# A change to a kernel

A Trainium2 kernel in raw Bass. Each change is traced through the code before it is run; then its result is given, and at the end why.

## The inputs

From the reference program:

~~~python
D_MODEL = 1024
BATCH = 1
SEQ = 256
DEPTH = 2
DEC_BATCH = 1
DEC_SEQ = 512
PAST_LEN = 128
N_MIXERS = 2
D_FF = 2816
FFN_RESIDUAL_WEIGHT = 0.5
CONV_WIDTH = 31
CONV_HALF = CONV_WIDTH // 2
N_HEADS = 8
QK_NOPE_DIM = 128
QK_ROPE_DIM = 64
V_HEAD_DIM = 128
Q_LORA_RANK = 384
KV_LORA_RANK = 256
ROPE_THETA = 10000.0
Q_BLOCK = 128
NORM_EPS = 1e-6
kernel_name = 'hybrid_conformer_mla_encoder'
_drawn_inputs = setup_inputs
def setup_inputs(seed: int = 0) -> dict:
    key = jax.random.key(seed)
    ks = iter(jax.random.split(key, 64))
    def w(shape, fan_in):
        return jax.random.normal(next(ks), shape, jnp.float32) * fan_in ** -0.5
    def g(n):
        return 1.0 + 0.01 * jax.random.normal(next(ks), (n,), jnp.float32)
    def b(n):
        return 0.01 * jax.random.normal(next(ks), (n,), jnp.float32)
    p = {}
    p['x_prompt'] = jax.random.normal(next(ks), (BATCH, SEQ, D_MODEL), jnp.float32)
    p['x_sample'] = jax.random.normal(next(ks), (DEC_BATCH, DEC_SEQ, D_MODEL), jnp.float32)
    def add_ffn(prefix):
        p[prefix + '_pre_g'] = g(D_MODEL)
        p[prefix + '_w_gate'] = w((D_MODEL, D_FF), D_MODEL)
        p[prefix + '_w_up'] = w((D_MODEL, D_FF), D_MODEL)
        p[prefix + '_w_down'] = w((D_FF, D_MODEL), D_FF)
        p[prefix + '_post_g'] = g(D_MODEL)
    add_ffn('l0_ffn1')
    p['l0_mix_pre_g'] = g(D_MODEL)
    p['l0_conv_w_pw1'] = w((D_MODEL, 2 * D_MODEL), D_MODEL)
    p['l0_conv_b_pw1'] = b(2 * D_MODEL)
    p['l0_conv_w_dw'] = w((CONV_WIDTH, D_MODEL), CONV_WIDTH)
    p['l0_conv_b_dw'] = b(D_MODEL)
    p['l0_conv_ln_g'] = g(D_MODEL)
    p['l0_conv_ln_b'] = b(D_MODEL)
    p['l0_conv_w_pw2'] = w((D_MODEL, D_MODEL), D_MODEL)
    p['l0_conv_b_pw2'] = b(D_MODEL)
    p['l0_mix_post_g'] = g(D_MODEL)
    add_ffn('l0_ffn2')
    add_ffn('l1_ffn1')
    p['l1_mix_pre_g'] = g(D_MODEL)
    p['l1_mla_w_dq'] = w((D_MODEL, Q_LORA_RANK), D_MODEL)
    p['l1_mla_q_norm_g'] = g(Q_LORA_RANK)
    p['l1_mla_w_uq'] = w((Q_LORA_RANK, N_HEADS * (QK_NOPE_DIM + QK_ROPE_DIM)), Q_LORA_RANK)
    p['l1_mla_w_dkv'] = w((D_MODEL, KV_LORA_RANK + QK_ROPE_DIM), D_MODEL)
    p['l1_mla_kv_norm_g'] = g(KV_LORA_RANK)
    p['l1_mla_w_uk'] = w((KV_LORA_RANK, N_HEADS * QK_NOPE_DIM), KV_LORA_RANK)
    p['l1_mla_w_uv'] = w((KV_LORA_RANK, N_HEADS * V_HEAD_DIM), KV_LORA_RANK)
    p['l1_mla_w_o'] = w((N_HEADS * V_HEAD_DIM, D_MODEL), N_HEADS * V_HEAD_DIM)
    p['l1_mix_post_g'] = g(D_MODEL)
    add_ffn('l1_ffn2')
    return p
def setup_inputs(seed=0):
    import zlib
    import numpy as np
    out = dict(_drawn_inputs(seed))
    spreads = {}
    factors = {'l0_ffn1_pre_g': 7.749,
     'l0_ffn1_post_g': 8.0,
     'l0_mix_pre_g': 7.321,
     'l0_conv_b_pw1': 4.33,
     'l0_conv_ln_g': 5.233,
     'l0_conv_ln_b': 4.063,
     'l0_mix_post_g': 7.168,
     'l0_ffn2_pre_g': 8.0,
     'l0_ffn2_post_g': 8.0,
     'l1_ffn1_pre_g': 8.0,
     'l1_ffn1_post_g': 8.0,
     'l1_mix_pre_g': 8.0,
     'l1_mla_q_norm_g': 8.0,
     'l1_mla_kv_norm_g': 8.0,
     'l1_mix_post_g': 64.0,
     'l1_ffn2_pre_g': 64.0,
     'l1_ffn2_post_g': 64.0,
     'l0_conv_b_dw': 4.219,
     'l0_conv_b_pw2': 3.575}
    for name, (base, spread) in spreads.items():
        noise = np.random.default_rng([zlib.crc32(name.encode()), seed]).standard_normal(out[name].shape)
        drawn = base * np.exp(spread * noise) if base else spread * noise
        out[name] = __import__('jax').numpy.asarray(drawn.astype(out[name].dtype))
    for name, factor in factors.items():
        out[name] = (out[name] * factor).astype(out[name].dtype)
    return out
~~~

## The kernel

This version passes the check below. Parts that the changes do not touch are left out, as marked.

~~~python
from contextlib import ExitStack
import concourse.bass as bass
from concourse import mybir
F32 = mybir.dt.float32
F32R = mybir.dt.float32r
I32 = mybir.dt.int32
ALU = mybir.AluOpType
ACT = mybir.ActivationFunctionType
AX_X = mybir.AxisListType.X
P = 128
D_MODEL = 1024
KT = D_MODEL // P
D_FF = 2816
PROMPT, SAMPLE = 256, 512
TOK = PROMPT + SAMPLE
TILES = TOK // P
HALF = TOK // 2
WIDE = 512
EPS = 1e-6
SUBS = ("ffn", "conv", "ffn", "ffn", "mla", "ffn")
CHUNKS = D_FF // P
FFN_BLOCKS = ((0, 4), (4, 2), (6, 4), (10, 4), (14, 4), (18, 4))
PLAIN = 4
# ... lines 24 to 31 stand in the diff
POOLED = [sum(g - 1 for g in POOL_TAPS[:c]) for c in range(CHAINS + 1)]
PAD = TAPS // 2
SEG = PROMPT + 2 * PAD
PADDED = SEG + SAMPLE + 2 * PAD
CONV_OUT = PADDED - 2 * PAD
PART = CONV_OUT // 2
CIN_SLOTS = 4
PHASES = 4
GROUP = P // PHASES
STEPS = 9
SPREAD = STEPS * PHASES
FAR = (PROMPT + 4 * PHASES) // PHASES
# ... lines 44 to 51 stand in the diff
QT, KVT = Q_RANK // P, KV_RANK // P
LAT = QT + KVT + 1
KV_COLS = KV_RANK + ROPE
PAIRS = HEADS // 2
SCALE = float(NOPE + ROPE) ** -0.5
# ... lines 57 to 70 left out
UNIT0, SLOT, LOADED, UNIT, SUM_NO = [], [], [], {}, {}
def place_units():
    for b, kind in enumerate(SUBS):
# ... lines 74 to 111 left out
def row_unit(b, c, h=0):
    if SUBS[b] == "ffn":
        return UNIT["row", b, c // 2 * 2, h]
    return UNIT0[b] + (2 * KT if SUBS[b] == "conv" else 15) + c
# ... lines 116 to 120 left out
VECS = _col
# ... lines 122 to 125 left out
PAIR_OUT = ((2, 2, 0, 1), (4, 5, 1, 0), (5, 6, 0, 0), (6, 7, 1, 1))
# ... lines 127 to 138 left out
class Plan:
# ... lines 140 to 145 left out
        self.up_start, self.up_end, self.out_start, self.out_end = [], [], [], []
        self.freed = {}
        self.clock = 0.0
# ... lines 149 to 151 left out
    def split(self):
        return TASKS[self.task][1] if self.task < len(TASKS) else UNITS
    def add(self, us, *step):
        self.steps.append(step)
        self.clock += us
# ... lines 157 to 159 left out
    def weights(self, ahead=7.0, until=None):
# ... lines 161 to 176 left out
def plan():
    s = Plan()
    def up(b, c, half, middle=()):
        q = s.q[b, c, half]
        s.weights(until=column_unit(b, c) + 1)
# ... lines 182 to 190 left out
        for c, half in order:
            s.q[b, c, half] = len(s.q)
    def down(b, n, t, h, j):
        c0, nc = blocks(b)[n]
# ... lines 195 to 197 left out
        s.weights(until=row_unit(b, c0 + nc - 1, h))
# ... lines 199 to 260 left out
    def convolution(b):
        dve = pool = s.clock
        at_d, at_p, inputs = [0, 0], [0, 0], [0]
        added = {}
        def splits(**until):
# ... lines 266 to 278 stand in the diff
                    at_p[:] = c + 1, 0
        def dve_until(clock):
            nonlocal dve
            while dve < clock and at_d[0] < inputs[0]:
                c, j = at_d
                if j < DVE_TAPS[c]:
                    s.add(0, "chain", c, j)
                    dve += 1.1
                    at_d[1] += 1
                else:
                    pool_until(dve)
                    if c not in added:
                        pool_until(1e9 if dve + 1.9 > clock else pool + 1e-9)
                        if c not in added:
                            dve = min(pool, clock)
                            continue
                    dve = max(dve, added[c]) + 1.3
                    s.add(0, "convolved", c)
                    at_d[:] = c + 1, 0
            dve = max(dve, clock)
        def on_dve(us, *step):
            nonlocal dve
            s.add(0, *step)
            dve += us
        def item(c, half):
# ... lines 304 to 337 stand in the diff
            pool_until(dve + 4)
            dve_until(dve + 2)
    def opening(b, order):
        for i, (c, half) in enumerate(order):
# ... lines 342 to 359 left out
    for b, kind in enumerate(SUBS):
# ... lines 361 to 409 left out
        else:
# ... lines 411 to 480 left out
            s.weights(until=row_unit(b, 3))
            for t in range(TILES):
                for h in range(2):
                    down(b, 0, t, h, 2 * t + h)
            s.weights(until=row_unit(b, 7))
            last_down(b)
# ... lines 487 to 493 stand in the diff
        def sbuf(name, shape, dt=F32):
            size = 4
            for n in shape[1:]:
                size *= n
            spot[name] = place[0]
            place[0] += (size + 31) // 32 * 32
            return nc.alloc_sbuf_tensor_at(name, shape, dt, offset=spot[name])
        def over(name, shape, offset, dt=F32):
            return nc.alloc_sbuf_tensor_at(name, shape, dt, offset=offset)
        def sem(name):
            return ctx.enter_context(nc.semaphore(name))
        x = sbuf("x", [P, TILES, D_MODEL])
        xn = sbuf("xn", [P, 2, KT, TOK], F32R)
# ... lines 507 to 517 left out
        rope = sbuf("rope", [P, TILES, 2, ROPE])
# ... lines 519 to 522 left out
        spare = (place[0] + 31) // 32 * 32
        room = nc.sbuf_usable_end - spare
# ... lines 525 to 533 left out
        assert room >= block_bytes + 3 * HALF * 4, room
        y_gained = over("y_gained", [P, D_MODEL], spot["xn"])
        cin = over("cin", [P, CIN_SLOTS, D_MODEL], spot["y"])
        co = over("co", [P, KT, TOK], spot["hid"])
        pacc = over("pacc", [P, 2, CONV_OUT], spare)
# ... lines 539 to 545 stand in the diff
        zs = over("zs", [P, 2, KT, P], spare + 2 * D_MODEL * 4)
        lat_tok = over("lat_tok", [P, TILES, Q_RANK + KV_RANK], spare)
        lat = over("lat", [P, 2, LAT, TOK], spot["y"], F32R)
        lat_g = over("lat_g", [P, Q_RANK + KV_RANK], spot["hid"] + 4 * TOK * 4)
        qn = over("qn", [P, 2, 2, TOK], spot["hid"] + 4 * TOK * 4, F32R)
        keys = over("keys", [P, TILES + 2, P], spot["hid"] + 4 * TOK * 4 + 2 * TOK * 4)
        kn = over("kn", [P, 2, 2, TOK], spot["w_hi"] + 4 * D_MODEL * 4, F32R)
        val = over("val", [P, 2, 2, TILES, VDIM], spot["w_stage"] + 4 * D_MODEL * 4, F32R)
        qr7 = [over("qr7_hi", [P, TOK], spot["g_pre"], F32R), over("qr7_lo", [P, TOK], spot["junk"], F32R)]
        probs = over("probs", [P, 3, SAMPLE], spare)
        pt = [[over("pt0_hi", [P, KEYS, 2 * P], spot["w_hi"] + 7 * D_MODEL * 4, F32R),
# ... lines 557 to 563 stand in the diff
        vec_loaded, ident_loaded, rope_loaded = sem("vec_loaded"), sem("ident_loaded"), sem("rope_loaded")
        pre_loaded, post_loaded, lat_g_loaded = sem("pre_loaded"), sem("post_loaded"), sem("lat_g_loaded")
        w_loaded = [sem(f"w_loaded{s}") for s in range(RING)]
        w_rounded, w_split = sem("w_rounded"), sem("w_split")
        up_full, act_done, prod_done, h_hi, up_done = (
            sem(n) for n in ("up_full", "act_done", "prod_done", "h_hi", "up_done"))
        out_full, y_done, y_sq, y_gain, x_done, x_sq = (
            sem(n) for n in ("out_full", "y_done", "y_sq", "y_gain", "x_done", "x_sq"))
        xn_ready, turn_full, turn_hi, turn_done = (
            sem(n) for n in ("xn_ready", "turn_full", "turn_hi", "turn_done"))
        newton = sem("newton")
        pair_full, pair_first, pair_sum, gate_done, pair_prod, pair_hi, pair_done = (sem(n) for n in (
            "pair_full", "pair_first", "pair_sum", "gate_done", "pair_prod", "pair_hi", "pair_done"))
# ... lines 577 to 585 stand in the diff
            sem(n) for n in ("lat_full", "lat_sq", "rope_part", "lat_done"))
        lat_turn_full, lat_hi, lat_turned = sem("lat_turn_full"), sem("lat_hi"), sem("lat_turned")
        blanks = sem("blanks")
        rq_full, rq_done, rq_turn_full, qr_hi, qr_done = (
            sem(n) for n in ("rq_full", "rq_done", "rq_turn_full", "qr_hi", "qr_done"))
        proj_full, proj_hi, proj_done = sem("proj_full"), sem("proj_hi"), sem("proj_done")
        s_full, s_max, s_nmax, s_exp, s_inv, p_done = (
            sem(n) for n in ("s_full", "s_max", "s_nmax", "s_exp", "s_inv", "p_done"))
        pt_full, pt_hi, pt_done = sem("pt_full"), sem("pt_hi"), sem("pt_done")
        pv_full, o_hi, o_done, stored = sem("pv_full"), sem("o_hi"), sem("o_done"), sem("stored")
# ... lines 596 to 601 left out
        def v(name, k):
            return vec[:, VEC[name] + k:VEC[name] + k + 1]
# ... lines 604 to 612 left out
        def sum_parts(b, i, part):
# ... lines 614 to 616 left out
            one, op, two = {1: ("21", ALU.add, "22"), 2: (1, ALU.subtract, "11"), 3: ("11", ALU.subtract, "21"),
# ... lines 618 to 632 left out
        def wait_free(engine, u):
# ... lines 634 to 636 left out
            if what == "up":
                engine.wait_ge(up_full, n)
# ... lines 639 to 661 left out
        def tap_in(c, j):
            return cin[:, c % CIN_SLOTS, j:j + CONV_OUT]
        def halves(t):
            return t.rearrange("p (a n) -> p a n", a=2)
        def taps_sum():
            return ps[:, 4:6, 0:PART]
        def phases(c):
            return cin[:, c % CIN_SLOTS, 0:PHASES * IN_N].rearrange("p (j n) -> p j n", j=PHASES)
        def sums_out(c):
# ... lines 671 to 676 stand in the diff
        LN_BANKS = (0, 2, 6)
        block = ctx.enter_context(nc.Block())
        @block.sync
        def _(sp):
            def row(to, n, loaded):
                sp.dma_start(to, rows[n:n + 1, :].broadcast_to([P, D_MODEL])).then_inc(loaded, 16)
            def load(u):
# ... lines 684 to 709 stand in the diff
            load_x(1)
            load_x(2)
            load(0)
# ... lines 713 to 721 left out
            sp.dma_start(vec[:, :], vectors).then_inc(vec_loaded, 16)
            sp.dma_start(rope[:, :, :, :], rope_in).then_inc(rope_loaded, 16)
            load(6)
            load(7)
            for u in [i for i in range(RING, UNITS) if LOADED[i]]:
                for b, kind in enumerate(SUBS):
# ... lines 728 to 730 left out
                    if u == middle and b > 0:
                        sp.wait_ge(y_gain, TILES * b)
                        row(g_post[:, :], POST_ROW + b, post_loaded)
                    if u == middle and kind != "mla" and b + 1 < len(SUBS):
                        sp.wait_ge(xn_ready, TILES * (b + 1))
# ... lines 736 to 742 stand in the diff
                if u == UNIT0[4] + LATENT_W:
                    sp.wait_ge(out_full, work.out_end[3])
                    sp.dma_start(lat_g[:, 0:Q_RANK], rows[Q_ROW:Q_ROW + 1, 0:Q_RANK].broadcast_to([P, Q_RANK])
                                 ).then_inc(lat_g_loaded, 16)
                    sp.dma_start(lat_g[:, Q_RANK:], rows[KV_ROW:KV_ROW + 1, 0:KV_RANK].broadcast_to([P, KV_RANK])
                                 ).then_inc(lat_g_loaded, 16)
                wait_free(sp, u)
# ... lines 750 to 764 stand in the diff
                sp.wait_ge(x_done, norm_no(5, t) + 1)
                sp.dma_start(y_out[toks(t), :], x[:, t, :]).then_inc(stored, 16)
            for h in range(2):
                sp.wait_ge(x_done, norm_no(5, TILES - 1) + 1 + h)
                sp.dma_start(y_out[toks(TILES - 1), half_row(h)], x[:, TILES - 1, half_row(h)]).then_inc(stored, 16)
            sp.wait_ge(stored, 16 * (TILES + 1))
# ... lines 771 to 844 left out
        def _(pe):
# ... lines 846 to 889 left out
            def down(b, n, t, h, j, d):
                c0, nc_ = blocks(b)[n]
# ... lines 892 to 901 left out
                else:
                    pe.wait_ge(o_done, 3 * (c0 + nc_ - 1) + t // 2 + 1)
# ... lines 904 to 912 left out
                for k in range(nc_):
                    if SUBS[b] == "ffn" and t in (0, 3) and h == 0:
                        if n == 0:
                            pe.wait_ge(up_done, work.q[b, k, t // 3] + 1)
                        elif k % 2 == 0:
                            pe.wait_ge(pair_done, 4 * (work.pairs[b, c0 + k, 1] // 2) + (3 if t == 0 else 4))
# ... lines 919 to 924 left out
            def turn(b, t):
                no = norm_no(b, t)
                pe.wait_ge(xn_ready, no + 1)
                for i in range(2):
                    if t in (2, 4) and b > 0:
                        pe.wait_ge(y_done, work.out_end[b - 1] - (2 if t == 2 else 0))
# ... lines 931 to 935 left out
                        mm = pe.transpose(ps[:, turn_bank(t) + i, k * P:(k + 1) * P],
                                          y[:, t, (4 * i + k) * P:(4 * i + k + 1) * P], ident[:, :])
                    mm.then_inc(turn_full, 1)
# ... lines 939 to 953 stand in the diff
                if t == 0:
                    pe.wait_ge(up_done, work.q[1, KT - 1, 1] + 1)
                    pe.wait_ge(conv_done, CHAINS)
# ... lines 957 to 966 stand in the diff
                        out, src = out[0:NEAR, :], co[:, k, 2 * t * PHASE_TOK:2 * t * PHASE_TOK + NEAR]
                    else:
                        src = co[:, k, (t - 2) * PHASE_TOK + NEAR:(t - 1) * PHASE_TOK]
# ... lines 970 to 979 left out
            def latent(which, t, i):
                pe.wait_ge(turn_done, 2 * norm_no(4, t + 1))
                pe.wait_ge(w_split, UNIT0[4] + (3 if which == "q" else 7))
                if i < 4:
                    pe.wait_ge(y_done, work.out_end[3] - 5 + i)
# ... lines 985 to 991 left out
            def lat_turn(which, t):
                pe.wait_ge(lat_done, work.lat[which, t] + 1)
                if t == 0:
                    pe.wait_ge(turn_done, 2 * norm_no(4, 5))
                else:
                    last = {3: ("q", 5), 4: ("kv", 2), 5: ("kv", 3)}.get(t, (which, t - 1)) if which == "kv" else (which, t - 1)
                    pe.wait_ge(lat_turned, work.lat_turn[last] + 1)
                bank, c0 = lat_bank(which, t), 0 if which == "q" else Q_RANK
# ... lines 1000 to 1003 left out
            def rope_q(t):
                pe.wait_ge(lat_turned, work.lat_turn["q", t] + 1)
                pe.wait_ge(w_split, UNIT0[4] + 8)
# ... lines 1007 to 1119 left out
        def _(act):
            def split(u):
# ... lines 1122 to 1127 left out
            def up(b, c, half, part, q):
# ... lines 1129 to 1132 left out
                if SUBS[b] == "conv":
                    if q - work.up_start[b] >= 2:
                        act.wait_ge(up_done, q - 1)
                    act.activation(act_out[:, q % 2, 0:HALF], ps[:, bank + 1, 0:HALF], ACT.Sigmoid,
                                   bias=v("b_pw1", KT + c)).then_inc(act_done, 1)
                else:
                    act.activation(act_out[:, q % 2, 0:HALF], ps[:, bank, 0:HALF], ACT.Silu).then_inc(act_done, 1)
            def take(b, c, half, q):
                c0 = max(s for s, _ in FFN_BLOCKS if s <= c)
# ... lines 1142 to 1144 left out
            def winograd(b, c, g, i, m):
# ... lines 1146 to 1151 left out
                elif i in (2, 4, 5, 6):
                    o = (2, 4, 5, 6).index(i)
                    _, n, chunk, half = PAIR_OUT[o]
# ... lines 1155 to 1157 left out
                    else:
                        act.wait_ge(pair_prod, 4 * no + o + 1)
                        act.activation(hid[:, 0, hid_chunk(c) + chunk, cols(half)], ps[:, PAIR_BANKS[1][i % 3], 0:HALF],
                                       ACT.Copy).then_inc(pair_hi, 1)
            def block_sum(b, n):
                i, part = SUM_STEPS[n]
                if part == "s":
                    act.wait_ge(sum_step, 16 * FFNS.index(b) + n + 1)
                    act.activation(sums[i][:, 0], raw_sums[i][:, 1], ACT.Copy).then_inc(sum_hi, 1)
            def spill(b, t):
                act.wait_ge(xn_ready, norm_no(b, t) + 1)
                act.dma_start(x_kept[toks(t), :], x[:, t, :]).then_inc(spilled, 16)
            def reload(b):
                act.wait_ge(pair_full, 7 * work.pairs[b, CHUNKS - 2, 1] + 4)
                for t in range(TILES):
                    act.dma_start(x[:, t, :], (x_kept if b > 0 else x_in)[toks(t), :]).then_inc(x_loaded[t], 16)
            squares = [(x_loaded[0], 0)]
            def squared(ins, done, n):
                ins.then_inc(done, 1)
                squares[0] = (done, n)
            def square(b, t):
                for h in range(2):
                    act.wait_ge(y_done, work.out_end[b] - 2 * (TILES - t) + h + 1)
                    act.wait_ge(*squares[0])
                    squared(act.activation(junk[:, half_row(h)], y[:, t, half_row(h)], ACT.Square,
                                           scale=square_scale(D_MODEL, factor(b)), accum_out=stat[:, 0, t, h:h + 1]),
# ... lines 1184 to 1198 left out
            def turn(b, t):
                for i in range(2):
                    act.wait_ge(turn_full, 2 * norm_no(b, t) + i + 1)
# ... lines 1202 to 1220 stand in the diff
                    act.wait_ge(ln_back, 2 * t + i + 1)
                    if t >= 2:
                        act.wait_ge(ln_done, 2 * (t - 1))
                    for k in range(4 * i, 4 * i + 4):
                        ins = act.activation(zs[:, t % 2, k, :], ps[:, base + i, k % 4 * P:(k % 4 + 1) * P],
                                             ACT.Silu, bias=v("ln_b", k), scale=v("ln_g", k))
                    ins.then_inc(ln_act, 1)
# ... lines 1228 to 1236 left out
            def lat_turn(which, t):
                k0, bank = 0 if which == "q" else QT, lat_bank(which, t)
                act.wait_ge(lat_turn_full, work.lat_turn[which, t] + 1)
                act.activation(lat[:, 0, k0:k0 + 3, toks(t)], ps[:, bank, 0:3 * P].rearrange(
                    "p (a n) -> p a n", a=3), ACT.Copy).then_inc(lat_hi, 1)
            def rope_turn(t):
                act.wait_ge(rq_turn_full, t + 1)
                for e, (hi, _) in enumerate(rope_places(t)):
                    for to, (p0, n) in hi:
                        ins = act.activation(to, turned_pairs(t, e, p0, n), ACT.Copy)
                ins.then_inc(qr_hi, 1)
            def proj(h, i):
                no, bank = 6 * h + i, 2 + i % 2
                act.wait_ge(proj_full, no + 1)
                if i < 2:
                    to, src = qn[:, h % 2, 0, cols(i)], ps[:, bank, 0:HALF]
                elif i < 4:
                    to, src = kn[:, h % 2, 0, cols(i - 2)], ps[:, bank, 0:HALF]
                else:
                    t0, nt = (0, 4) if i == 4 else (4, 2)
                    to = val[:, h % 2, 0, t0:t0 + nt, :]
                    src = ps[:, bank, 0:nt * P].rearrange("p (a n) -> p a n", a=nt)
                act.activation(to, src, ACT.Copy).then_inc(proj_hi, 1)
            def score(n):
# ... lines 1261 to 1264 left out
                act.activation(probs[:, n % 3, 0:nk], ps[:, n % 2, 0:nk], ACT.Exp, bias=soft[:, 1, n % 3:n % 3 + 1],
                               scale=SCALE, accum_out=soft[:, 2, n % 3:n % 3 + 1]).then_inc(s_exp, 1)
# ... lines 1267 to 1327 left out
        def _(dve):
# ... lines 1329 to 1378 left out
            def take(b, c, half, q):
                c0 = max(s for s, _ in FFN_BLOCKS if s <= c)
# ... lines 1381 to 1386 left out
            def winograd(b, c, g, i, m):
# ... lines 1388 to 1399 left out
                def low(o):
                    if g:
                        _, _, chunk, half = PAIR_OUT[o]
# ... lines 1403 to 1436 left out
            def block_sum(b, n):
# ... lines 1438 to 1447 left out
                out, one, two, op = sum_parts(b, i, part)
# ... lines 1449 to 1476 left out
            def scale(b, t):
# ... lines 1478 to 1481 left out
                dve.wait_ge(x_loaded[t], 16 * (FFNS.index(b) + 2))
                for h in range(2):
                    dve.wait_ge(y_gain, norm_no(b, t) + 1 + h)
# ... lines 1485 to 1505 left out
            def turn(b, t):
                for i in range(2):
                    dve.wait_ge(turn_hi, 2 * norm_no(b, t) + i + 1)
                    dst = [xn[:, j, 4 * i:4 * i + 4, toks(t)] for j in range(2)]
                    dve.tensor_tensor(dst[1], ps[:, turn_bank(t) + i, :].rearrange("p (a n) -> p a n", a=4),
                                      dst[0].bitcast(F32), ALU.subtract).then_inc(turn_done, 1)
# ... lines 1512 to 1518 stand in the diff
                    for f, n in ((0, PAD), (PAD + PROMPT, 2 * PAD), (SEG + PAD + SAMPLE, PAD)):
                        dve.memset(cin[:, slot, f:f + n], 0.0).then_inc(pads, 1)
                near, far = (cin[:, slot, f:f + n].rearrange("p (n i) -> p i n", i=PHASES)
                             for f, n in ((PAD, PROMPT), (SEG + PAD, SAMPLE)))
                gated(c, q, ((near, 0, PHASES, NEAR), (far[:, 0:1, :], PROMPT, 1, P)) if half == 0
                      else ((far[:, 1:, :], 0, PHASES - 1, P),))
            def gated(c, q, parts):
                for to, f, i, n in parts:
                    a, gate = (t[:, f:f + i * n].rearrange("p (i n) -> p i n", i=i)
                               for t in (ps[:, 2 * (q % 2), :], act_out[:, q % 2, :]))
                    ins = dve.scalar_tensor_tensor(to, a, v("b_pw1", c), gate, ALU.add, ALU.mult)
# ... lines 1530 to 1587 stand in the diff
                dve.wait_ge(ln_full, t + 1)
                for i in range(2):
                    dve.bn_stats(bn[:, t, 6 * i:6 * i + 6], ps[:, base + i, :]).then_inc(ln_stat, 1)
# ... lines 1591 to 1601 left out
            def roped(ins):
                parts[0] += 1
                ins.then_inc(rope_part, 1)
            def lat_norm(which, t):
                q, i = which == "q", work.lat[which, t]
                n, which_stat, c0 = Q_RANK if q else KV_RANK, 0 if q else 1, 0 if q else Q_RANK
                two = slice(t, t + 2)
# ... lines 1609 to 1622 left out
                for j in range(2):
                    ins = dve.scalar_tensor_tensor(lat_tok[:, t + j, c0:c0 + n], src[:, j, 0:n], both_c[j][7],
                                                   lat_g[:, c0:c0 + n], ALU.mult, ALU.mult)
                    if not q:
# ... lines 1627 to 1630 left out
                        ins = dve.tensor_tensor(keys[:, t + j, :].rearrange("p (o n) -> p o n", o=2), a, b_, ALU.add)
# ... lines 1632 to 1652 left out
            def rope_turn(t):
                dve.wait_ge(qr_hi, t + 1)
                for e, places in enumerate(rope_places(t)):
                    for (hi, (p0, n)), (lo, _) in zip(*places):
                        ins = dve.tensor_tensor(lo, turned_pairs(t, e, p0, n), hi.bitcast(F32), ALU.subtract)
                ins.then_inc(qr_done, 1)
            def proj(h, i):
                no, bank = 6 * h + i, 2 + i % 2
                dve.wait_ge(proj_hi, no + 1)
                if i < 2:
                    to, src = [qn[:, h % 2, j, cols(i)] for j in range(2)], ps[:, bank, 0:HALF]
                elif i < 4:
                    to, src = [kn[:, h % 2, j, cols(i - 2)] for j in range(2)], ps[:, bank, 0:HALF]
                else:
                    t0, nt = (0, 4) if i == 4 else (4, 2)
                    to = [val[:, h % 2, j, t0:t0 + nt, :] for j in range(2)]
# ... lines 1669 to 1683 left out
            def probs_turn(n):
                nt, j = Q_KEYS[n % 6][1] // P, n // 2
                dve.wait_ge(pt_hi, n + 1)
                to = [pt[j % 2][i][:, 0:nt, n % 2 * P:(n % 2 + 1) * P] for i in range(2)]
                dve.tensor_tensor(to[1], ps[:, 4 + n % 2, 0:nt * P].rearrange("p (a n) -> p a n", a=nt),
                                  to[0].bitcast(F32), ALU.subtract).then_inc(pt_done, 1)
            def value(j):
                q0 = j % 3 * 2 * P
                dve.wait_ge(o_hi, j + 1)
                dve.tensor_tensor(xn[:, 1, j // 3, q0:q0 + 2 * P], ps[:, 6 + j % 2, 0:2 * P],
                                  xn[:, 0, j // 3, q0:q0 + 2 * P].bitcast(F32), ALU.subtract).then_inc(o_done, 1)
            waited = [False, False]
            for kind, *at in work.steps:
# ... lines 1697 to 1722 left out
                elif kind == "glu":
                    glu(*at)
                elif kind == "chain":
# ... lines 1726 to 1733 stand in the diff
                    stats(*at)
                elif kind == "lat_norm":
                    lat_norm(*at)
# ... lines 1737 to 1756 left out
def kernel(**inputs):
# ... lines 1758 to 1776 left out
    for kind, pre in WEIGHT_SETS:
# ... lines 1778 to 1815 left out
    vectors = np.zeros((P, VECS), np.float32)
    def column(name, t):
        t = t.reshape(-1, P).T
        vectors[:, VEC[name]:VEC[name] + t.shape[1]] = t
    for name in ("b_pw1", "b_dw", "ln_g", "ln_b"):
# ... lines 1821 to 1837 stand in the diff
    rows[PW2_ROW] = a["l0_conv_b_pw2"]
    rows[Q_ROW, :Q_RANK] = a["l1_mla_q_norm_g"]
    rows[KV_ROW, :KV_RANK] = a["l1_mla_kv_norm_g"]
    freq = (10000.0 ** (-np.arange(0, ROPE, 2) / ROPE)).astype(np.float32)
    place = np.concatenate([phase_major(np.arange(n)) for n in (PROMPT, SAMPLE)]).astype(np.float32)
    angle = place[:, None] * freq[None, :]
    cos, sin = np.cos(angle), np.sin(angle)
    rope = np.stack([np.concatenate([cos, cos], 1), np.concatenate([-sin, sin], 1)], 1)
    rope = rope.reshape(TILES, P, 2, ROPE).transpose(1, 0, 2, 3)
# ... lines 1847 to 1853 stand in the diff
    kept = nc.dram_tensor("x_kept", (TOK, D_MODEL), F32, kind="Internal").ap()
    trunk(nc, *args, out, kept)
    got = np.asarray(run_bass_kernel_spmd(nc, [arrays], core_ids=[0]).results[0]["y_out"])
    return (np.ascontiguousarray(token_order(got[:PROMPT]))[None],
            np.ascontiguousarray(token_order(got[PROMPT:]))[None])
~~~

## The check

Each version is built for the chip and then run in the instruction-level simulator with its race detector on. The run must end, and the outputs must be finite and agree with the reference within bounds. A version can fail by a data race, a semaphore race, a deadlock, NaN or inf, wrong values, a read of memory that it has not written, or a refusal by the build. The simulator fills memory that was never written with NaN and refuses most reads of bytes that still belong to an earlier tile.

## Change 1, to the kernel above

~~~diff
--- before.py
+++ after.py
@@ -24,8 +24,9 @@
 FFNS = [b for b, kind in enumerate(SUBS) if kind == "ffn"]
 ROW_BLOCKS = ((0, 4), (4, 4))
 TAPS = 31
-CHAINS = 5
-POOL_TAPS = (11,) * CHAINS
+CHAINED_CHUNKS, SPREAD_CHUNKS = (0, 1, 2, 4, 6), (3, 5, 7)
+CHAINS = len(CHAINED_CHUNKS)
+POOL_TAPS = (9,) * CHAINS
 DVE_TAPS = [TAPS - g for g in POOL_TAPS]
 CHAINED = [sum(DVE_TAPS[:c]) for c in range(CHAINS + 1)]
 PRODUCTS = [sum(POOL_TAPS[:c]) for c in range(CHAINS + 1)]
@@ -44,8 +45,8 @@
 OUT_N = FAR + SAMPLE // PHASES
 IN_N = OUT_N + STEPS - 1
 NEAR, PHASE_TOK = PROMPT // PHASES, TOK // PHASES
-GROUPS = PHASES * (KT - CHAINS)
-SPREAD_IN = GROUPS * SPREAD + GROUP + GROUPS
+GROUPS = PHASES * len(SPREAD_CHUNKS)
+LATE = 6
 HEADS = 8
 NOPE, ROPE, VDIM = 128, 64, 128
 Q_RANK, KV_RANK = 384, 256
@@ -266,13 +267,13 @@
             nonlocal pool
             before_ = s.split
             s.weights(**until)
-            pool = max(pool, s.clock if s.split > before_ else 0) + 2.4 * (s.split - before_)
+            pool = max(pool, s.clock if s.split > before_ else 0) + 2.6 * (s.split - before_)
         def pool_until(clock):
             nonlocal pool
             while pool < clock and at_p[0] < inputs[0]:
                 c, k = at_p
                 s.add(0, "product", c, k)
-                pool += 1.85 if k > 0 else 0.9
+                pool += 2.05 if k > 0 else 0.9
                 at_p[1] += 1
                 if at_p[1] == POOL_TAPS[c]:
                     added[c] = pool
@@ -304,34 +305,32 @@
             up(b, c, half)
             pool_until(s.clock)
             dve_until(s.clock + 0.7)
-            while half == 0 and at_d[0] < c + 1 - CIN_SLOTS:
-                dve_until(dve + 1)
+            while half == 0 and c - CIN_SLOTS in CHAINED_CHUNKS and at_d[0] <= CHAINED_CHUNKS.index(c - CIN_SLOTS):
+                pool_until(dve + 4)
+                dve_until(dve + 2)
             on_dve(0.9, "glu", b, c, half, s.q[b, c, half])
             if half == 1:
-                inputs[0] = min(c + 1, CHAINS)
+                inputs[0] = sum(i <= c for i in CHAINED_CHUNKS)
             splits()
-        def taps(c):
-            for r in range(PHASES):
-                g = PHASES * (c - CHAINS) + r
-                s.add(3.05, "taps", c, r, g)
+        def taps(c, rs=range(PHASES)):
+            for r in rs:
+                s.add(3.0, "taps", c, r, PHASES * SPREAD_CHUNKS.index(c) + r)
                 pool_until(s.clock)
                 dve_until(s.clock)
-                if g + 2 < GROUPS:
-                    on_dve(1.3, "spread", g + 2)
                 if r % 2 == 1:
-                    on_dve(0.6, "gather", c, r // 2)
+                    on_dve(0.8, "gather", c, r // 2)
                 splits()
         item(0, 1)
         item(1, 1)
         for c in range(2, KT):
+            if c == 5:
+                taps(3, (0, 1))
             item(c, 0)
-            if c == CHAINS + 1:
-                for g in range(2):
-                    on_dve(1.3, "spread", g)
-                taps(CHAINS)
+            if c == 5:
+                taps(3, (2, 3))
             item(c, 1)
-        for c in range(CHAINS + 1, KT):
-            taps(c)
+        taps(5)
+        taps(7)
         s.add(0, "bring_last")
         splits(until=row_unit(b, 5))
         while at_d[0] < CHAINS:
@@ -487,7 +486,7 @@
         s.up_end.append(len(s.q))
         s.out_end.append(len(s.d))
     return s
-def trunk(nc, x_in, weights, vectors, rows, rope_in, spread_in, ident_in, y_out, x_kept):
+def trunk(nc, x_in, weights, vectors, rows, rope_in, spread_in, bias_in, ident_in, y_out, x_kept):
     work = plan()
     with ExitStack() as ctx:
         place, spot = [(nc.sbuf_base + 31) // 32 * 32], {}
@@ -539,7 +538,8 @@
         spread_w_at = (spare + 2 * CONV_OUT * 4 + 31) // 32 * 32
         spread_w = over("spread_w", [P, 2, SPREAD * GROUP], spread_w_at)
         spread_at = spread_w_at + 2 * SPREAD * GROUP * 4
-        spread_v = over("spread_v", [P, SPREAD_IN], spread_at)
+        late_spread_w = over("late_spread_w", [P, GROUPS - LATE, SPREAD * GROUP], spot["xn"])
+        out_bias = over("out_bias", [P, GROUPS], spread_at)
         phased = [over(f"phased{i}", [P, PHASES, IN_N], spot[n]) for i, n in enumerate(("g_pre", "g_post"))]
         tap_out = [t[:, 0:CONV_OUT] for t in (y[:, 4, :], y[:, 5, :], junk)]
         xh = over("xh", [P, 2, D_MODEL], spare)
@@ -557,7 +557,7 @@
                over("pt0_lo", [P, KEYS, 2 * P], spot["w_stage"] + 7 * D_MODEL * 4, F32R)],
               [over("pt1_hi", [P, KEYS, 2 * P], spare + 3 * SAMPLE * 4, F32R),
                over("pt1_lo", [P, KEYS, 2 * P], spare + 3 * SAMPLE * 4 + KEYS * 2 * P * 4, F32R)]]
-        assert room >= max(spread_at - spare + SPREAD_IN * 4, 4 * D_MODEL * 4,
+        assert room >= max(spread_at - spare + GROUPS * 4, 4 * D_MODEL * 4,
                            TILES * (Q_RANK + KV_RANK) * 4, 3 * SAMPLE * 4 + 2 * KEYS * 2 * P * 4), room
         ps = ctx.enter_context(nc.psum_tensor("ps", [P, 8, WIDE], F32))
         x_loaded = [sem(f"x_loaded{t}") for t in range(TILES)]
@@ -577,9 +577,10 @@
         sum_step, sum_hi, w_sum, spilled = (sem(n) for n in ("sum_step", "sum_hi", "w_sum", "spilled"))
         pads, taps_full, tap_done, product_done, pool_added, conv_done = (sem(n) for n in (
             "pads", "taps_full", "tap_done", "product_done", "pool_added", "conv_done"))
-        spread_loaded, spread_done, gathered = sem("spread_loaded"), sem("spread_done"), sem("gathered")
-        sent = [sem(f"sent{c}") for c in range(CHAINS, KT)]
-        brought = [sem(f"brought{c}") for c in range(CHAINS, KT)]
+        bias_loaded, gathered = sem("bias_loaded"), sem("gathered")
+        spread_loaded = [sem(f"spread_loaded{g}") for g in range(GROUPS)]
+        sent = [sem(f"sent{g}") for g in range(GROUPS)]
+        brought = [sem(f"brought{c}") for c in SPREAD_CHUNKS]
         ln_full, ln_stat, ln_xh, ln_back, ln_act, ln_hi, ln_done = (
             sem(n) for n in ("ln_full", "ln_stat", "ln_xh", "ln_back", "ln_act", "ln_hi", "ln_done"))
         lat_full, lat_sq, rope_part, lat_done = (
@@ -671,6 +672,8 @@
             return cin[:, c % CIN_SLOTS, 0:TOK].rearrange("p (r n) -> p r n", r=PHASES)
         def quarter(j):
             return slice(j * GROUP, (j + 1) * GROUP)
+        def spread_of(g):
+            return spread_w[:, g % 2, :] if g < LATE else late_spread_w[:, g - LATE, :]
         def out_place(c, r, q):
             i = PHASES - 1 - q
             return co[quarter(r), c, i * PHASE_TOK:(i + 1) * PHASE_TOK]
@@ -684,26 +687,34 @@
                 sp.dma_start(w_stage[:, SLOT[u], :], weights[WHERE[u]]).then_inc(w_loaded[SLOT[u]], 16)
             def load_x(t):
                 sp.dma_start(x[:, t, :], x_in[toks(t), :]).then_inc(x_loaded[t], 16)
-            def send(c):
-                to = phased[(c - CHAINS) % 2]
-                if c == CHAINS:
-                    sp.wait_ge(xn_ready, 2 * TILES)
-                    sp.wait_ge(y_gain, TILES)
-                if c >= CHAINS + 2:
-                    sp.wait_ge(taps_full, PHASES * (c - 1 - CHAINS))
-                sp.wait_ge(pads, 3 * (CIN_SLOTS + c - CHAINS + 1))
-                sp.wait_ge(up_done, work.q[1, c, 1] + 1)
-                for r in range(PHASES):
-                    for j in range(PHASES):
-                        sp.dma_start(to[quarter(j), r, :], phases(c)[quarter(r), j, :]).then_inc(sent[c - CHAINS], 16)
+            def load_spread(g):
+                if 2 <= g < LATE:
+                    sp.wait_ge(taps_full, g - 1)
+                elif g == LATE:
+                    sp.wait_ge(up_full, work.up_end[1])
+                sp.dma_start(spread_of(g), spread_in[g]).then_inc(spread_loaded[g], 16)
+            def send(c, r):
+                e = SPREAD_CHUNKS.index(c)
+                if r == 0:
+                    if e == 0:
+                        sp.wait_ge(xn_ready, 2 * TILES)
+                        sp.wait_ge(y_gain, TILES)
+                    elif e == 2:
+                        sp.wait_ge(taps_full, PHASES)
+                    sp.wait_ge(pads, 3 * (4 + e))
+                    sp.wait_ge(up_done, work.q[1, c, 1] + 1)
+                for j in range(PHASES):
+                    sp.dma_start(phased[e % 2][quarter(j), r, :], phases(c)[quarter(r), j, :]
+                                 ).then_inc(sent[PHASES * e + r], 16)
             def bring(c):
+                e = SPREAD_CHUNKS.index(c)
                 for a in range(2):
-                    sp.wait_ge(gathered, 2 * (c - CHAINS) + a + 1)
+                    sp.wait_ge(gathered, 2 * e + a + 1)
                     for r in (2 * a, 2 * a + 1):
                         if (c, r) == (KT - 1, PHASES - 1):
                             return
                         for q in range(PHASES):
-                            sp.dma_start(out_place(c, r, q), sums_out(c)[quarter(q), r, :]).then_inc(brought[c - CHAINS], 16)
+                            sp.dma_start(out_place(c, r, q), sums_out(c)[quarter(q), r, :]).then_inc(brought[e], 16)
             load_x(0)
             row(g_pre[:, :], PRE_ROW, pre_loaded)
             sp.dma_start(ident[:, :], ident_in).then_inc(ident_loaded, 16)
@@ -736,7 +747,9 @@
                         row(g_pre[:, :], PRE_ROW + b + 1, pre_loaded)
                 if u == UNIT0[1]:
                     sp.wait_ge(pair_done, 4 * (CHUNKS - PLAIN) // 2)
-                    sp.dma_start(spread_v[:, :], spread_in).then_inc(spread_loaded, 16)
+                    sp.dma_start(out_bias[:, :], bias_in).then_inc(bias_loaded, 16)
+                    load_spread(0)
+                    load_spread(1)
                 if u == UNIT0[2]:
                     sp.wait_ge(y_done, work.out_start[1] + 2 * TILES)
                     row(g_pre[:, :], PRE_ROW + 2, pre_loaded)
@@ -750,15 +763,26 @@
                 if u == row_unit(4, 4):
                     row(g_pre[:, :], PRE_ROW + 5, pre_loaded)
                 load(u)
-                if u == row_unit(1, 3):
-                    send(CHAINS)
-                    bring(CHAINS)
-                elif u == row_unit(1, 5):
-                    send(CHAINS + 1)
+                if u == UNIT0[1] + 15:
+                    for r in range(PHASES):
+                        send(3, r)
+                elif u == row_unit(1, 1):
+                    load_spread(2)
+                    load_spread(3)
+                elif u == row_unit(1, 3):
+                    load_spread(4)
+                    load_spread(5)
+                    bring(3)
+                    for r in range(PHASES):
+                        send(5, r)
                 elif u == row_unit(1, 7):
-                    send(CHAINS + 2)
-                    bring(CHAINS + 1)
-                    bring(CHAINS + 2)
+                    load_spread(6)
+                    load_spread(7)
+                    for r in range(PHASES):
+                        send(7, r)
+                        load_spread(8 + r)
+                    bring(5)
+                    bring(7)
                     row(g_pre[:, :], PW2_ROW, pre_loaded)
                     row(g_post[:, :], POST_ROW + 1, post_loaded)
             for t in range(TILES - 1):
@@ -939,15 +963,14 @@
             def taps(c, r, g):
                 if g == 0:
                     pe.wait_ge(turn_done, 2 * norm_no(2, 0))
-                if r == 0:
-                    pe.wait_ge(sent[c - CHAINS], 16 * PHASES * PHASES)
+                pe.wait_ge(sent[g], 16 * PHASES)
                 if g >= PHASES and r % 2 == 0:
                     pe.wait_ge(gathered, g // 2 - 1)
-                pe.wait_ge(spread_done, g + 1)
+                pe.wait_ge(spread_loaded[g], 16)
                 for m in range(STEPS):
                     mm = pe.matmul(ps[:, 6 + r // 2, r % 2 * 2 * P:r % 2 * 2 * P + OUT_N],
-                                   spread_w[:, g % 2, m * P:(m + 1) * P],
-                                   phased[(c - CHAINS) % 2][:, r, m:m + OUT_N], start=m == 0, stop=m == STEPS - 1)
+                                   spread_of(g)[:, m * P:(m + 1) * P],
+                                   phased[g // PHASES % 2][:, r, m:m + OUT_N], start=m == 0, stop=m == STEPS - 1)
                 mm.then_inc(taps_full, 1)
             def stats(t):
                 base = LN_BANKS[t % 3]
@@ -957,10 +980,10 @@
                 if t >= 3:
                     pe.wait_ge(ln_act, 2 * (t - 2))
                 for k in range(KT):
-                    if t == 0 and k >= CHAINS:
-                        pe.wait_ge(brought[k - CHAINS], 16 * PHASES * PHASES)
+                    if t == 0 and k in SPREAD_CHUNKS:
+                        pe.wait_ge(brought[SPREAD_CHUNKS.index(k)], 16 * PHASES * PHASES)
                     out = ps[:, base + k // 4, k % 4 * P:(k % 4 + 1) * P]
-                    if k < CHAINS:
+                    if k in CHAINED_CHUNKS:
                         src = co[:, k, toks(t)] if t < 2 else co[:, k, PROMPT + t - 2:TOK:PHASES]
                     elif t < 2:
                         pe.transpose(out, co[:, k, (2 * t + 1) * PHASE_TOK - NEAR:(2 * t + 1) * PHASE_TOK + NEAR], ident[:, :])
@@ -1202,19 +1225,19 @@
                     act.activation(xn[:, 0, 4 * i:4 * i + 4, toks(t)], ps[:, turn_bank(t) + i, :].rearrange(
                         "p (a n) -> p a n", a=4), ACT.Copy).then_inc(turn_hi, 1)
             def bring_last():
-                act.wait_ge(gathered, 2 * (KT - CHAINS))
+                act.wait_ge(gathered, 2 * len(SPREAD_CHUNKS))
                 for q in range(PHASES):
                     act.dma_start(out_place(KT - 1, PHASES - 1, q), sums_out(KT - 1)[quarter(q), PHASES - 1, :]
-                                  ).then_inc(brought[KT - 1 - CHAINS], 16)
+                                  ).then_inc(brought[-1], 16)
             def product(c, k):
-                n = PRODUCTS[c] + k
-                act.wait_ge(up_done, work.q[1, c, 1] + 1)
+                n, chunk = PRODUCTS[c] + k, CHAINED_CHUNKS[c]
+                act.wait_ge(up_done, work.q[1, chunk, 1] + 1)
                 act.wait_ge(*squares[0])
                 if n >= 3:
                     c_ = max(i for i in range(CHAINS) if PRODUCTS[i] <= n - 3)
                     act.wait_ge(pool_added, POOLED[c_] + max(n - 3 - PRODUCTS[c_], 1))
-                act.activation(tap_out[n % 3], tap_in(c, DVE_TAPS[c] + k), ACT.Copy,
-                               scale=v("w_dw", c * TAPS + DVE_TAPS[c] + k)).then_inc(product_done, 1)
+                act.activation(tap_out[n % 3], tap_in(chunk, DVE_TAPS[c] + k), ACT.Copy,
+                               scale=v("w_dw", chunk * TAPS + DVE_TAPS[c] + k)).then_inc(product_done, 1)
             def back(t):
                 base = LN_BANKS[t % 3]
                 for i in range(2):
@@ -1512,7 +1535,9 @@
             def glu(b, c, half, q):
                 slot = c % CIN_SLOTS
                 dve.wait_ge(act_done, q + 1)
-                if c >= CHAINS:
+                if half == 0 and c - CIN_SLOTS in CHAINED_CHUNKS:
+                    dve.wait_ge(conv_done, CHAINED_CHUNKS.index(c - CIN_SLOTS) + 1)
+                if c in SPREAD_CHUNKS:
                     glu_phased(c, half, q)
                     return
                 if half == 0 and c < CIN_SLOTS:
@@ -1530,58 +1555,54 @@
                 ins.then_inc(up_done, 1)
             def glu_phased(c, half, q):
                 if half == 0:
-                    dve.wait_ge(conv_done, c + 1 - CIN_SLOTS)
+                    if c - CIN_SLOTS in SPREAD_CHUNKS:
+                        dve.wait_ge(brought[SPREAD_CHUNKS.index(c - CIN_SLOTS)], 16 * PHASES * PHASES)
                     for n in (0, FAR, IN_N - PHASES):
                         dve.memset(phases(c)[:, :, n:n + PHASES], 0.0).then_inc(pads, 1)
                 near = phases(c)[:, :, PHASES:PHASES + NEAR]
                 far = phases(c)[:, :, FAR + PHASES:FAR + PHASES + P]
                 gated(c, q, ((near, 0, PHASES, NEAR), (far[:, 0:1, :], PROMPT, 1, P)) if half == 0
                       else ((far[:, 1:, :], 0, PHASES - 1, P),))
-            def spread(g):
+            def gather(c, a):
+                g = PHASES * SPREAD_CHUNKS.index(c) + 2 * a
+                dve.wait_ge(taps_full, g + 2)
                 if g == 0:
-                    dve.wait_ge(spread_loaded, 16)
-                if g >= 2:
-                    dve.wait_ge(taps_full, g - 1)
-                diagonal = spread_v[:, GROUPS * SPREAD:GROUPS * SPREAD + GROUP]
-                dve.tensor_tensor(spread_w[:, g % 2, :].rearrange("p (s n) -> p s n", s=SPREAD),
-                                  diagonal.rearrange("p (o n) -> p o n", o=1).broadcast_to([P, SPREAD, GROUP]),
-                                  spread_v[:, g * SPREAD:(g + 1) * SPREAD].rearrange("p (s o) -> p s o", o=1
-                                                                                     ).broadcast_to([P, SPREAD, GROUP]),
-                                  ALU.mult).then_inc(spread_done, 1)
-            def gather(c, a):
-                g = PHASES * (c - CHAINS) + 2 * a
-                dve.wait_ge(taps_full, g + 2)
-                at = GROUPS * SPREAD + GROUP + g
-                bias = spread_v[:, at:at + 2].rearrange("p (r o) -> p r o", o=1)
+                    dve.wait_ge(bias_loaded, 16)
+                if a == 0:
+                    for r in range(PHASES):
+                        dve.wait_ge(sent[g + r], 16 * PHASES)
+                bias = out_bias[:, g:g + 2].rearrange("p (r o) -> p r o", o=1)
                 src = ps[:, 6 + a, :].rearrange("p (r n) -> p r n", r=2)
                 for f, to, n in ((0, 0, PROMPT // PHASES), (FAR, PROMPT // PHASES, SAMPLE // PHASES)):
                     ins = dve.tensor_tensor(sums_out(c)[:, 2 * a:2 * a + 2, to:to + n], src[:, :, f:f + n],
                                             bias.broadcast_to([P, 2, n]), ALU.add)
                 ins.then_inc(gathered, 1)
             def chain(c, j):
-                w = v("w_dw", c * TAPS + j)
+                chunk = CHAINED_CHUNKS[c]
+                w = v("w_dw", chunk * TAPS + j)
                 if j == 0:
-                    dve.wait_ge(pads, 3 * min(c + 1, CIN_SLOTS))
-                    dve.wait_ge(up_done, work.q[1, c, 1] + 1)
+                    dve.wait_ge(pads, 3 * min(c + 1, 3))
+                    dve.wait_ge(up_done, work.q[1, chunk, 1] + 1)
                     if c == 0:
                         dve.wait_ge(y_done, work.out_end[0])
                     else:
                         dve.wait_ge(conv_done, c)
-                    ins = dve.tensor_scalar(taps_sum(), halves(tap_in(c, j)), w, None, ALU.mult)
+                    ins = dve.tensor_scalar(taps_sum(), halves(tap_in(chunk, j)), w, None, ALU.mult)
                 else:
                     dve.wait_ge(tap_done, CHAINED[c] + j)
-                    ins = dve.scalar_tensor_tensor(taps_sum(), halves(tap_in(c, j)), w, taps_sum(), ALU.mult, ALU.add)
+                    ins = dve.scalar_tensor_tensor(taps_sum(), halves(tap_in(chunk, j)), w, taps_sum(), ALU.mult, ALU.add)
                 ins.then_inc(tap_done, 1)
             def convolved(c):
+                chunk = CHAINED_CHUNKS[c]
                 dve.wait_ge(tap_done, CHAINED[c + 1])
                 dve.wait_ge(pool_added, POOLED[c + 1])
                 for to, n, a, f in ((0, PROMPT, 0, 0), (PROMPT, PART - SEG, 0, SEG), (PROMPT + PART - SEG, PART, 1, 0)):
-                    out, one, two = (co[:, c, to:to + n], pacc[:, c % 2, a * PART + f:a * PART + f + n],
+                    out, one, two = (co[:, chunk, to:to + n], pacc[:, c % 2, a * PART + f:a * PART + f + n],
                                      taps_sum()[:, a, f:f + n])
                     if to == 0:
                         out = out.rearrange("p (i n) -> p n i", i=PHASES)
                         one, two = (t.rearrange("p (n i) -> p n i", i=PHASES) for t in (one, two))
-                    ins = dve.scalar_tensor_tensor(out, one, v("b_dw", c), two, ALU.add, ALU.add)
+                    ins = dve.scalar_tensor_tensor(out, one, v("b_dw", chunk), two, ALU.add, ALU.add)
                 ins.then_inc(conv_done, 1)
             def stats(t):
                 base, c = LN_BANKS[t % 3], columns(0, t)
@@ -1726,8 +1747,6 @@
                     chain(*at)
                 elif kind == "convolved":
                     convolved(*at)
-                elif kind == "spread":
-                    spread(*at)
                 elif kind == "gather":
                     gather(*at)
                 elif kind == "stats":
@@ -1821,17 +1840,16 @@
         column(name, a["l0_conv_" + name])
     column("w_dw", a["l0_conv_w_dw"].reshape(TAPS, KT, P).transpose(1, 0, 2))
     w_dw, b_dw = a["l0_conv_w_dw"], a["l0_conv_b_dw"]
-    by_tap = np.zeros((PHASES, GROUP, GROUPS, SPREAD), np.float32)
+    spread = np.zeros((GROUPS, PHASES, GROUP, SPREAD, GROUP), np.float32)
     bias = np.zeros((PHASES, GROUP, GROUPS), np.float32)
+    own = np.arange(GROUP)
     for g in range(GROUPS):
-        c0 = CHAINS * P + g * GROUP
+        c0 = SPREAD_CHUNKS[g // PHASES] * P + g % PHASES * GROUP
         for j in range(PHASES):
             for n in range(SPREAD):
                 if 0 <= n + j - PHASES < TAPS:
-                    by_tap[j, :, g, n] = w_dw[n + j - PHASES, c0:c0 + GROUP]
+                    spread[g, j, own, n, own] = w_dw[n + j - PHASES, c0:c0 + GROUP]
             bias[j, :, g] = b_dw[c0:c0 + GROUP]
-    diagonal = np.concatenate([np.eye(GROUP, dtype=np.float32)] * PHASES)
-    spread = np.concatenate([by_tap.reshape(P, -1), diagonal, bias.reshape(P, -1)], 1)
     rows = np.zeros((ROWS, D_MODEL), np.float32)
     for i in range(6):
         rows[PRE_ROW + i], rows[POST_ROW + i] = a[PRE[i]], a[POST[i]]
@@ -1847,7 +1865,8 @@
     arrays = {"x_in": np.ascontiguousarray(np.concatenate([phase_major(a["x_prompt"][0]),
                                                                phase_major(a["x_sample"][0])])),
               "weights": units, "vectors": vectors, "rows": rows,
-              "rope_in": np.ascontiguousarray(rope.astype(np.float32)), "spread_in": spread, "ident_in": np.eye(P, dtype=np.float32)}
+              "rope_in": np.ascontiguousarray(rope.astype(np.float32)), "spread_in": spread.reshape(GROUPS, P, -1),
+              "bias_in": bias.reshape(P, GROUPS), "ident_in": np.eye(P, dtype=np.float32)}
     nc = bacc.Bacc("TRN2", target_bir_lowering=False, num_devices=1, dynamic_dma_scratch_size=1024)
     args = [nc.dram_tensor(n, t.shape, F32, kind="ExternalInput").ap() for n, t in arrays.items()]
     out = nc.dram_tensor("y_out", (TOK, D_MODEL), F32, kind="ExternalOutput").ap()
~~~

### Trace

1. Hunks in order.
   - Constants: chained chunks 0, 1, 2, 4, 6, spread chunks 3, 5, 7, `POOL_TAPS` 9, `GROUPS` still 12, `LATE = 6`.
   - `convolution` plan: clock weights, the slot-reuse loop, taps of chunk 3 placed around `item(5, ·)`, no `spread` step.
   - `trunk` gains `bias_in`. `late_spread_w` goes over `xn`, and `out_bias` at `spread_at`.
   - Semaphores: `bias_loaded`, 12 `spread_loaded`, 12 `sent`, 3 `brought`.
   - SP: `load_spread`, per-row `send`, `bring`, new trigger units.
   - PE: `taps` and `stats`. ACT: `bring_last`, `product`. DVE: `glu`, `glu_phased`, `gather`, `chain`, `convolved`.
   - Host: a full `spread` array and `bias`.

2. Do the host values match the removed DVE product? Previously `spread_w[p, s, n]` was diagonal[p, n] times by_tap[p, g, s], with p = (j, own). Now `spread[g, j, own, n, own]` has only scalar or length-32 indices, so each assignment fills 32 diagonal cells. The reshape gives [12, 128, 1152], and slice m takes s = 4m..4m+3. c0 is `SPREAD_CHUNKS[g // 4] * 128 + g % 4 * 32`, which matches the `PHASES * index + r` of taps. The dict order x_in, weights, vectors, rows, rope, spread, bias, ident equals the parameter order. The values agree.

3. Slots of `cin` (4). Chunks 0, 4 use slot 0; 1, 5 slot 1; 2, 6 slot 2; 3, 7 slot 3.
   - Chunk 4 waits conv_done 1, chunk 5 waits 2, chunk 6 waits 3, from `CHAINED_CHUNKS.index(c - CIN_SLOTS) + 1`.
   - `convolved` itself waits pool_added, so the ACT products, which the pool adds consume, are over too.
   - Chunk 7 waits `brought[0]` at 256. `bring(3)` issues 2·2·4 = 16 DMAs of 16, which is 256.
   - Chunks 4 and 6 do not clear pads, but 0 and 2 cleared the same slots and only chained data entered them since.

4. `pads` counts: 3 each from 0, 1, 2, 3, 5, 7. Send waits `3 * (4 + e)`: 12, 15, 18, exactly after chunks 3, 5, 7. Chain waits 3, 6, 9, 9, 9. Both are right.

5. Could `gather` overwrite input still being sent? `sums_out(3)` lies on the bytes of `phases(3)`. At a = 0 the code waits `sent[g + r]` at 64 for all four r. Each (e, r) issues four DMAs, 64 in all, on its own semaphore. a = 1 follows on DVE. No overlap.

6. `phased`: [4, 204] floats, 3264 bytes inside a 4096-byte row buffer. e = 0 waits xn_ready 12 and y_gain 6 before touching g_pre or g_post; e = 1 uses g_post later on the same queue. e = 2 reuses g_pre after taps_full 4, when chunk 3 has been multiplied. The rows reloaded afterwards follow `bring(7)`, which waits gathered 6. The middle-of-block row loads depend partly on left-out lines 728 to 730.

7. `spread_w` two slots: g = 2 waits taps_full 1, 3 waits 2, 4 waits 3, 5 waits 4, each the completion of group g − 2. Loads of g = 0 and 1 now go by DMA at `UNIT0[1]`, earlier than the old DVE write. They follow `wait_ge(pair_done, 4 * (CHUNKS - PLAIN) // 2)` = 36, all pairs of block 0. The users of those spare bytes stand in left-out lines 525 to 533; as far as printed lines show, they serve the pairs. `taps` waits `spread_loaded[g]` at 16, one DMA per semaphore.

8. `late_spread_w`: 6·1152·4 = 27648 bytes inside `xn`, 2·8·768·4 = 49152. Who still reads xn? The up matmuls of block 1, and g = 6 waits `up_full` at `up_end[1]`. `up_end` is appended at the end of each block beside `out_end`. That up_full rises once per q is in left-out lines; act_done and up_done rise once per q. Groups 7 to 11 follow on the same SP queue behind that wait. The next writers of xn come after stats, and `stats(0)` waits all `brought`, so all taps are over. If the count holds, the area is free on both sides.

9. Does the SP order close a cycle? `load(6)`, `load(7)` and `range(RING, ...)` suggest a ring of 8.
   - Unit +15 needs chunk 3's ups; then send(3) needs up_done of chunk 3.
   - Units +16, +17 need chunk 4's ups, which PE runs before `taps(3, (0, 1))`. Those taps need spreads 0, 1 and sent 0, 1, all issued by then. SP then passes taps_full 1 and 2 and loads spreads 2 and 3.
   - PE runs item(5, 0), then taps 2, 3, then item(5, 1). Units +18, +19 need item(5, 1). Spreads 4 and 5 need taps_full 3 and 4. `bring(3)` needs gathered 2, whose gathers are planned before item(5, 1). send(5) needs glu(5, 1).
   - Units +20 on need chunk 6's ups, later. glu(7, 0) waits `brought[0]`, issued after +19. Unit +23 needs chunk 7's ups, then spreads 6, 7 and send(7). `taps(5)` stands after item(7, 1).
   No wait points backward.

10. Plan loop: at item(4, 0) inputs is 3, at (5, 0) it is 4, at (6, 0) it is 4 with index 2 needed. Each pass advances dve, so it ends. At c = 7 inputs reaches 5 and the final drain can finish all chains.

11. PSUM: taps in banks 6 and 7, gated ups in 0 to 3, chains in 4 and 5. g = 4 waits gathered 1, g = 6 waits 2, g = 8 waits 3, g = 10 waits 4, so a bank is drained before its next `start`. The Trainium skill says `start`'s first_mm clears bits, not data, over the bank; the r = 0 sum in that bank is already complete when r = 1 starts. `gather` reads bank 6 + a only after both of its groups, and PE does not return there before `gathered`.

12. `brought[2]`: `bring(7)` stops before r = 3, giving 12 DMAs, and `bring_last` adds 4, so 256. `gathered` 6 guards it. Semaphores: about 20 more on top of roughly 100, under the 256 per core that the Trainium skill's overview gives, of which some are reserved. `out_bias` takes 48 bytes where `spread_v` took 1904, so space shrinks.

13. `stats`: chunks in `CHAINED_CHUNKS` read `co[:, k]`, written by `convolved` under `chunk`; others read the phase layout that `out_place` wrote. The weights and biases in chain, product and convolved use `chunk`, while counters use the index. `tap_out` rotation keeps its n − 3 wait with the recomputed `PRODUCTS` and `POOLED`.

14. Weighing: every printed wait counts out and no cycle appears. The riskiest access is the DMA of `late_spread_w` over `xn`, closed by `sp.wait_ge(up_full, work.up_end[1])`; next is the earlier DMA into the spare bytes, closed by pair_done 36. What remains uncertain is the left-out count of up_full and the left-out spare layout. The forecast is a pass, with a data race as the likeliest alternative.

Verdict before the run: it passes the check (chance of passing: 75 in 100).

### Result

The version passed the check. It also gave the right result on a Trainium2 chip.

## Why change 1 passed

A near version failed with a data race:

~~~text
RaceCondition: Single-core race (core 0)
WRITE(cin_78) without proper synchronization with prior op READ(cin_78) that updates sent2 to 16, but this WRITE only waited on sent2 >= 0. The prior op is SDMA packets on HWDGE queue of SP (qSPDynamicHW) engines 0,1,2,3,4,5,6,7,8,9,10,11,12,13,14,15 (#105 on engine 0).
Prior Instruction I-290 :  SP DMACopy out=[dt.float32@phased0_84_set+408:[[816, 32], [1, 204]]] in=[dt.float32@cin_78_set+265216:[[4096, 32], [1, 204]]] queue=qSPDynamicHW mode=Copy oob_is_err=True cce_op=AluOpType.bypass single_packet=False ant_dge_precooked=False  update:S[sent2]+=16
[cut]
~~~

From that version to this one:

~~~diff
--- before.py
+++ after.py
@@ -1569,4 +1569,7 @@
                 if g == 0:
                     dve.wait_ge(bias_loaded, 16)
+                if a == 0:
+                    for r in range(PHASES):
+                        dve.wait_ge(sent[g + r], 16 * PHASES)
                 bias = out_bias[:, g:g + 2].rearrange("p (r o) -> p r o", o=1)
                 src = ps[:, 6 + a, :].rearrange("p (r n) -> p r n", r=2)
~~~

The riskiest place is `gather(c, 0)`. It writes `sums_out(c)`, columns 0 to 767 of the `cin` slot over two calls, on the bytes that `send(c, r)` still reads through `phases(c)`. The first call covers rows 0 and 1, so columns 0 to 383 on all partitions. Its wait `dve.wait_ge(taps_full, g + 2)` proves only that r = 0 and 1 were sent, since `taps` now waits per row with `pe.wait_ge(sent[g], 16 * PHASES)`.

The near version lacks the three lines `if a == 0:` / `for r in range(PHASES):` / `dve.wait_ge(sent[g + r], 16 * PHASES)`. Its message fits: the read at offset 265216 is partition 64, slot 3, column 0, so chunk 3, r = 2, j = 0, the first `sent[2]` increment, to 16. It goes to `phased0` offset 408, row 2. The write "only waited on sent2 >= 0". The message does not name the writer. After the send, the first printed write to those columns is the a = 0 gather of chunk 3, and the added lines make just that gather wait on `sent[2]`.

The added waits ask 64 on each of four semaphores, which is all four DMAs of each row. The a = 1 call needs none of its own: `taps_full` g + 2 then covers all four rows. The rule comes from the code and the message. The DMA page agrees that only the full increment means the transfer is done.

The trace in hindsight. Step 5 decided it: it asked whether `gather` could overwrite input still being sent, and closed on the wait that the near version lacks. It did not say that `taps_full` covers only rows 0 and 1 there.

Step 10 has a slip: "At c = 7 inputs reaches 5" is late, since `sum(i <= c for i in CHAINED_CHUNKS)` is 5 after item(6, 1). The conclusion stands. The other counts hold on recount: 256 on `brought`, 64 on `sent`, 36 on `pair_done`, 27648 bytes, 48 against 1904.

Steps 7, 8 and 9 leaned on left-out lines: the spare layout, the count of `up_full`, and a ring of 8. The pass and the right chip result show no fault there on the runs made; they do not print those lines.

To carry over. When one completion wait over a whole transfer is split into waits per part, check every later writer of the source buffer: a count reached after the first parts does not show that the later ones have been read.
